# A change to a kernel

A Trainium2 kernel in Tile. Each change is traced through the code before it is run; then its result is given, and at the end why.

## The inputs

From the reference program:

~~~python
D_MODEL = 2048
BATCH = 1
SEQ = 256
DEPTH = 1
MEM_LEN = 256
D_MIX = 2 * D_MODEL
GM_WIDTH = D_MODEL // 2 * 2 // 2 * 2 // 2
GM_WIDTH = D_MIX // 2
GM_GROUPS = 4
GM_CHUNK = 128
SSM_WIDTH = D_MIX - GM_WIDTH
SSM_HEADDIM = 64
SSM_HEADS = SSM_WIDTH // SSM_HEADDIM
SSM_GROUPS = 8
SSM_STATE = 128
SSM_CONV = 4
SSM_CHUNK = 128
SSM_CONV_CH = SSM_WIDTH + 2 * SSM_GROUPS * SSM_STATE
IN_COLS = 2 * GM_WIDTH + SSM_WIDTH + SSM_CONV_CH + SSM_HEADS
XA_HEADS = 4
XA_HEADDIM = D_MODEL // XA_HEADS
D_FF = 5632
EPS = 1e-6
kernel_name = "hybrid_gmlp_ssd_macaron_memxattn"
_drawn_inputs = setup_inputs
def setup_inputs(seed: int = 0) -> dict:
    key = jax.random.key(seed)
    ks = jax.random.split(key, 32)
    f32 = jnp.float32
    def nrm(k, shape, scale):
        return jax.random.normal(k, shape, f32) * scale
    def gain(k, shape):
        return 1.0 + 0.1 * jax.random.normal(k, shape, f32)
    L = DEPTH
    dt0 = jnp.exp(jax.random.uniform(ks[12], (L, SSM_HEADS), f32) * (np.log(0.1) - np.log(0.001)) + np.log(0.001))
    dt_bias = dt0 + jnp.log(-jnp.expm1(-dt0))
    return {
        "x": nrm(ks[0], (BATCH, SEQ, D_MODEL), 1.0),
        "mem": nrm(ks[1], (BATCH, MEM_LEN, D_MODEL), 1.0),
        "ffn1_norm": gain(ks[2], (L, D_MODEL)),
        "ffn1_w_gu": nrm(ks[3], (L, D_MODEL, 2 * D_FF), D_MODEL ** -0.5),
        "ffn1_w_down": nrm(ks[4], (L, D_FF, D_MODEL), D_FF ** -0.5),
        "mix_norm": gain(ks[5], (L, D_MODEL)),
        "w_in": nrm(ks[6], (L, D_MODEL, IN_COLS), D_MODEL ** -0.5),
        "gm_v_norm": gain(ks[7], (L, GM_WIDTH)),
        "gm_w_s": nrm(ks[8], (L, GM_GROUPS, GM_CHUNK, GM_CHUNK), GM_CHUNK ** -0.5),
        "gm_b_s": gain(ks[9], (L, GM_GROUPS, GM_CHUNK)),
        "ssm_conv_w": nrm(ks[10], (L, SSM_CONV, SSM_CONV_CH), SSM_CONV ** -0.5),
        "ssm_conv_b": nrm(ks[11], (L, SSM_CONV_CH), 0.02),
        "ssm_dt_bias": dt_bias,
        "ssm_a_log": jnp.log(jax.random.uniform(ks[13], (L, SSM_HEADS), f32, 1.0, 16.0)),
        "ssm_d": gain(ks[14], (L, SSM_HEADS)),
        "ssm_norm": gain(ks[15], (L, SSM_WIDTH)),
        "w_out": nrm(ks[16], (L, D_MIX, D_MODEL), D_MIX ** -0.5),
        "xa_norm": gain(ks[17], (L, D_MODEL)),
        "mem_norm": gain(ks[18], (L, D_MODEL)),
        "xa_w_q": nrm(ks[19], (L, D_MODEL, D_MODEL), D_MODEL ** -0.5),
        "xa_w_kv": nrm(ks[20], (L, D_MODEL, 2 * D_MODEL), D_MODEL ** -0.5),
        "xa_w_o": nrm(ks[21], (L, D_MODEL, D_MODEL), D_MODEL ** -0.5),
        "ffn2_norm": gain(ks[22], (L, D_MODEL)),
        "ffn2_w_gu": nrm(ks[23], (L, D_MODEL, 2 * D_FF), D_MODEL ** -0.5),
        "ffn2_w_down": nrm(ks[24], (L, D_FF, D_MODEL), D_FF ** -0.5),
        "final_norm": gain(ks[25], (D_MODEL,)),
    }
def setup_inputs(seed=0):
    import zlib
    import numpy as np
    out = dict(_drawn_inputs(seed))
    spreads = {}
    factors = {'ssm_conv_b': 3.972, 'xa_norm': 7.312, 'mem_norm': 5.096, 'ffn2_norm': 6.719}
    for name, (base, spread) in spreads.items():
        noise = np.random.default_rng([zlib.crc32(name.encode()), seed]).standard_normal(out[name].shape)
        drawn = base * np.exp(spread * noise) if base else spread * noise
        out[name] = __import__('jax').numpy.asarray(drawn.astype(out[name].dtype))
    for name, factor in factors.items():
        out[name] = (out[name] * factor).astype(out[name].dtype)
    return out
~~~

## The kernel

This version passes the check below. Parts that the changes do not touch are left out, as marked.

~~~python
from contextlib import ExitStack
import concourse.bass as bass
import concourse.tile as tile
from concourse import mybir
from concourse.masks import make_identity
from concourse._compat import with_exitstack
F32 = mybir.dt.float32
F32R = mybir.dt.float32r
U16 = mybir.dt.uint16
AF = mybir.ActivationFunctionType
ALU = mybir.AluOpType
AX = mybir.AxisListType
PSUM = bass.MemoryType.PSUM
DRAM = bass.MemoryType.DRAM
P = 128
D = 2048
S = 256
NT = S // P
DFF = 5632
GM = 2048
SSM = 2048
HEADS = 32
HD = 64
GROUPS = 8
REP = HEADS // GROUPS
CONV = 4
XH = 4
XD = D // XH
EPS = 1e-6
BIG = 3.0e38
NC = 512
KG = 4
KP = 2
LOG1P_TERMS = 9
C_FFN1, C_MIX, C_SSM, C_XA, C_MEM, C_FFN2 = (16 * i for i in range(6))
C_CW = 96
C_CB = C_CW + 128
C_GB = C_CB + 32
N_COLS = C_GB + 4
@with_exitstack
def hybrid_layer(ctx: ExitStack, tc: tile.TileContext, x, xt, mem, memt, w_gu1, w_dn1, w_in, w_s, w_out,
                 w_q, w_kv, w_o, w_gu2, w_dn2, cols, rows, gm_vn, fin, out):
    nc = tc.nc
    const = ctx.enter_context(tc.tile_pool(name="const", bufs=1))
    wraw = ctx.enter_context(tc.tile_pool(name="wraw", bufs=3))
    whigh = ctx.enter_context(tc.tile_pool(name="whigh", bufs=3))
    wlow = ctx.enter_context(tc.tile_pool(name="wlow", bufs=2))
    wsum = ctx.enter_context(tc.tile_pool(name="wsum", bufs=1))
    wshigh = ctx.enter_context(tc.tile_pool(name="wshigh", bufs=1))
    wslow = ctx.enter_context(tc.tile_pool(name="wslow", bufs=1))
    big = ctx.enter_context(tc.tile_pool(name="big", bufs=12))
    tmp = ctx.enter_context(tc.tile_pool(name="tmp", bufs=6))
    small = ctx.enter_context(tc.tile_pool(name="small", bufs=2))
    mm = ctx.enter_context(tc.tile_pool(name="mm", bufs=8, space=PSUM))
    dram = ctx.enter_context(tc.tile_pool(name="dram", bufs=1, space=DRAM))
    steps, put_off = [0], []
    def pe(ins):
        return tc.keep_in_program_order(ins)
    def matmul(out, lhsT, rhs, start=False, stop=False):
        return pe(nc.tensor.matmul(out, lhsT=lhsT, rhs=rhs, start=start, stop=stop))
    def transpose(out, in_, identity):
        return pe(nc.tensor.transpose(out=out, in_=in_, identity=identity))
    def later(fn, by=1, bankless=False):
        put_off.append((steps[0] + by, len(put_off), fn, bankless))
    def step(shut=False, of=1):
        steps[0] += of
        for job in sorted(put_off, key=lambda j: j[:2]):
            if job[0] <= steps[0] and (job[3] or not shut):
                put_off.remove(job)
                job[2]()
    def slot(shape, dtype, name):
        return big.tile(shape, dtype, name=name, tag="slot")
    def half_k(dtype, name):
        return tmp.tile([P, NC], dtype, name=name, tag="t2k")
    def side(name):
        return mm.tile([P, NC], F32, name=name, tag="bank")
    h = [const.tile([P, NT, NC], F32, name=f"h{n}") for n in range(4)]
    x_v = x.rearrange("(t p) d -> p t d", p=P)
    def x_load(i, queue=nc.sync):
        c = i * KP * P
        queue.dma_start(out=h[c // NC][:, :, c % NC:c % NC + KP * P], in_=x_v[:, :, c:c + KP * P])
    def turned_load(w, i, queue, to=None):
        to = half_k(F32, "turned").rearrange("p (k s) -> p k s", k=KP) if to is None else to
        queue.dma_start(out=to, in_=w[i * KP * P:(i + 1) * KP * P, :].rearrange("(k p) s -> p k s", p=P))
        return to
    x_turned = {0: turned_load(xt, 0, nc.scalar)}
    col = const.tile([P, N_COLS], F32, name="col")
    nc.sync.dma_start(out=col[:, :C_MIX], in_=cols[:, :C_MIX])
    x_turned[2] = turned_load(xt, 2, nc.scalar)
    warm = const.tile([P, 1], F32, name="warm")
    nc.vector.memset(warm, 0.0)
    nc.scalar.activation(warm, warm, AF.Silu)
    rowb = const.tile([P, 3, HEADS], F32, name="rowb")
    ident = const.tile([P, P], F32, name="ident")
    make_identity(nc, ident)
    ones = const.tile([P, P], F32, name="ones")
    nc.gpsimd.memset(ones, 1.0)
    neghalf = const.tile([P, NT], F32, name="neghalf")
    nc.gpsimd.memset(neghalf, -0.5)
    pair = const.tile([2 * HEADS, HEADS], F32, name="pair")
    nc.gpsimd.tensor_tensor(out=pair, in0=ident[:2 * HEADS, :HEADS], in1=ident[:2 * HEADS, HEADS:2 * HEADS], op=ALU.add)
    PLAIN = {(0, 0): 0, (0, 1): 1, (1, 0): 2, (1, 1): 3}
    FOR_SUMS = {(0, 0): 0, (1, 0): 1, (1, 1): 2, (0, 1): 3}
    def behind(instructions):
        order = ExitStack()
        for ins in instructions:
            order.enter_context(tc.issue_after(ins))
        return order
    last_load = []
    def from_dram(lined=True, **kw):
        with behind(last_load if lined and planned else ()):
            ins = nc.sync.dma_start(**kw).ins
        if lined:
            last_load[:] = [ins]
    def load(w, r0, cs, at, fine=False):
        raw = wraw.tile([P, 2 * KP, NC], F32, name="raw")
        rows = w[r0:r0 + KP * P, :]
        if at is PLAIN and cs[1] == cs[0] + NC:
            from_dram(out=raw.rearrange("p (k j) n -> p k j n", j=2), in_=rows[:, cs[0]:cs[0] + 2 * NC].rearrange(
                "(k p) (j n) -> p k j n", p=P, j=2))
# ... lines 121 to 135 left out
    def plan(w, r0, cs, kinds, order=None):
        for i in order or range(len(kinds)):
            planned.append((w, r0 + i * KP * P, cs, FOR_SUMS if kinds[i] == "S" else PLAIN))
    def weights(w, r0, cs, at):
        key = id(w), r0, cs
        raw = ready.pop(key) if key in ready else load(w, r0, cs, at)
        if planned and planned[0][0] is w and planned[0][1:3] == (r0, cs):
            planned.pop(0)
            for item in planned[:2]:
                if (id(item[0]), *item[1:3]) not in ready:
                    ready[id(item[0]), item[1], item[2]] = load(*item)
        return raw
    last_cast = []
    def high(pool, x, n):
        t = pool.tile([P, 2 * KP, NC], F32R, name="hi")
        with behind(last_cast):
            last_cast[:] = [nc.scalar.copy(out=t[:, :n], in_=x[:, :n]).ins]
        return t
    last_split = []
    def split_op(**kw):
        with behind(last_split):
            last_split[:] = [nc.vector.tensor_tensor(**kw).ins]
    def low(pool, x, hi, n):
        t = pool.tile([P, 2 * KP, NC], F32R, name="lo")
        split_op(out=t[:, :n], in0=x[:, :n], in1=hi[:, :n].bitcast(F32), op=ALU.subtract)
        return t
    def split(raw, fine=False):
        if not fine:
            hi = high(whigh, raw, 2 * KP)
            return hi, low(wlow, raw, hi, 2 * KP)
        hi = whigh.tile([P, 2 * KP, NC], F32R, name="hi")
        lo = wlow.tile([P, 2 * KP, NC], F32R, name="lo")
        for b in range(2 * KP):
            nc.scalar.copy(out=hi[:, b], in_=raw[:, b])
            split_op(out=lo[:, b], in0=raw[:, b], in1=hi[:, b].bitcast(F32), op=ALU.subtract)
        return hi, lo
    def split_sums(raw):
        t = wsum.tile([P, 4, NC], F32, name="sum")
        split_op(out=t[:, 0:2], in0=raw[:, 0:3:2], in1=raw[:, 3:4].broadcast_to([P, 2, NC]), op=ALU.add)
        split_op(out=t[:, 2], in0=t[:, 0], in1=raw[:, 2], op=ALU.add)
        split_op(out=t[:, 3], in0=t[:, 2], in1=raw[:, 1], op=ALU.add)
        hi = high(whigh, raw, 3)
        lo = low(wlow, raw, hi, 3)
        thi = high(wshigh, t, 4)
        tlo = low(wslow, t, thi, 4)
        return [(hi[:, i], lo[:, i]) for i in range(3)] + [(thi[:, i], tlo[:, i]) for i in range(4)]
    def proj_tok(w, r0, xts, cs, evac, kts=D // P):
        n = kts // KP
        ps = {}
        for i in range(n):
# ... lines 186 to 189 left out
            for t, k in order:
                if t not in ps:
                    ps[t] = [side("acc") for _ in range(2)]
                kt = i * KP + k
                xt = xts[kt // KG][:, kt % KG, :]
                xh, xl = xt[:, t * P:(t + 1) * P], xt[:, S + t * P:S + (t + 1) * P]
                first, last = kt == 0, kt == n * KP - 1
# ... lines 197 to 204 left out
    SOWN = {"m2": (2, 1), "m3": (7, 2), "m4": (3, 6)}
    SHARED = {"m1": (0, 0), "m6": (6, 5), "m5": (5, 3), "m7": (4, 4)}
    HOME = {(0, 0): "m2", (0, 1): "m3", (1, 0): "m4", (1, 1): "c11"}
    def tokens(x, k, t=None):
        f, n = (0, NT) if t is None else (t, 1)
        if len(x.shape) == 4:
            return tuple(x[:, i, 2 * k + f:2 * k + f + n].rearrange("p f s -> p (f s)") for i in range(2))
        return tuple(x[:, k, i * S + f * P:i * S + (f + n) * P] for i in range(2))
    def proj_sum(w, r0, xps, kinds, cs, mid, evac, order=None, fine=0, by_token=False):
# ... lines 214 to 218 left out
        def product(name, pairs, stop):
            start = name not in banks
            if start:
                banks[name] = side("acc")
            seq = [x for ah, al, bh, bl in pairs for x in ((ah, bh), (ah, bl), (al, bh))]
            for m, (a, b) in enumerate(seq):
                matmul(banks[name], a, b, start=start and m == 0, stop=stop and m == len(seq) - 1)
        def last_two():
            splits = []
# ... lines 228 to 238 left out
        for m, i in enumerate(order):
            end = m == n - 1
            if by_token and m == n - 2:
                assert kinds[i] == kinds[order[-1]] == "C"
                last_two()
# ... lines 244 to 246 left out
            if sums:
# ... lines 248 to 252 left out
                for name in names:
                    f, b = {**SOWN, **SHARED}[name]
                    product(name, [(x[:, 0, f], x[:, 1, f], *parts[b])],
                            m == s_at[-1] if name in SHARED else end)
                    if m == s_at[-1] and name == "m7":
                        mid([banks[k] for k in ("m1", "m6", "m5", "m7")])
            else:
# ... lines 260 to 265 left out
                for a, ((t, j), ks) in enumerate(turns):
                    name = HOME[t, j]
                    product(name, [(*tokens(x, k, t), hi[:, 2 * k + j], lo[:, 2 * k + j]) for k in ks],
                            m == (c_at[-1] if name == "c11" else n - 1))
                    if end and ks[-1] == KP - 1:
                        evac(t, j, banks[name])
                    if a == len(turns) // 2 - 1:
# ... lines 273 to 276 left out
    def proj_feat(w, xts, n0):
        ps = {}
        n = D // P // (2 * KP)
        for i in range(n):
            raw = wraw.tile([P, 2 * KP, NC], F32, name="raw")
# ... lines 282 to 287 left out
            for a in range(0, len(order), 4):
                for w_part in (hi, lo):
                    for k, c in order[a:a + 4]:
                        kt = 2 * i * KP + k
                        if c not in ps:
                            ps[c] = side("acc")
                        xt = xts[kt // KG][:, kt % KG, :]
                        w_kc = w_part[:, k, c * P:(c + 1) * P]
                        if w_part is hi:
# ... lines 297 to 301 left out
    def sum_sq(ss, src):
        junk = half_k(F32, "junk")
        return nc.scalar.activation(junk, src, AF.Square, accum_out=ss)
    def rstd_of(ss, name):
        n = ss.shape[1]
        r = small.tile([P, n], F32, name=f"rstd_{name}", bufs=1)
        ms = small.tile([P, n], F32, name="ms")
        nc.vector.tensor_reduce(out=ms, in_=ss, axis=AX.X, op=ALU.add)
        nc.vector.tensor_scalar(out=ms, in0=ms, scalar1=1.0 / D, scalar2=EPS, op0=ALU.mult, op1=ALU.add)
        nc.gpsimd.tensor_tensor(out=r, in0=ms, in1=neghalf[:, :n], op=ALU.pow)
        return r
    def write_planes(srcs, n=NC):
        planes = dram.tile([len(srcs) * P, 2, n], U16, name="planes", tag="planes", bufs=4)
        for t, src in enumerate(srcs):
            halves = tmp.tile([P, 2 * n], U16, name="halves", tag="t2k")
            nc.scalar.copy(out=halves.rearrange("p (b n) -> p b n", b=2),
                           in_=src.bitcast(U16).rearrange("p (n b) -> p b n", b=2))
            nc.gpsimd.dma_start(out=planes[t * P:(t + 1) * P].rearrange("p b n -> p (b n)"), in_=halves)
        return planes
    def read_turned(to, planes, c0, n, lined=False):
        from_dram(lined, out=to, in_=planes[:, :, c0:c0 + n].rearrange("s b n -> (s b) n"), transpose=True)
    def turn_over(srcs, by, put, lined=False):
        planes = write_planes(srcs)
        def fetch(q):
            to = half_k(F32, "turned")
            read_turned(to.bitcast(U16).rearrange("p (k s) -> p k s", k=KP), planes, q * P, KP * P, lined)
            later(lambda: put(to.rearrange("p (k s) -> p k s", k=KP), q), by=by[1], bankless=True)
        for q in (0, 2):
            later(lambda q=q: fetch(q), by=by[0] + (0 if lined else q / 4), bankless=True)
    def in_turn(src, last, op, c0=None):
        if not src.tensor.name.startswith("turned") or c0 is not None and c0 < C_MIX:
            return op()
        with behind(last):
            ins = op()
        last[:] = [ins.ins]
        return ins
    def to_operand(srcs, dst, q, c0=None, of=None):
        of = q if of is None else of
        if isinstance(srcs, list):
            ps = side("tpose").rearrange("p (k s) -> p k s", k=2)
            for k in range(2):
                for t in range(NT):
                    transpose(out=ps[:, k, t * P:(t + 1) * P],
                              in_=srcs[t][:, (of + k) * P:(of + k + 1) * P], identity=ident)
        else:
            ps = srcs
        if c0 is None:
            hi = in_turn(ps, last_cast, lambda: nc.scalar.copy(out=dst[:, q:q + 2, :S], in_=ps))
# ... lines 350 to 353 left out
            for k in range(2):
                hi = in_turn(ps, last_cast, lambda k=k: nc.scalar.activation(
                    dst[:, q + k, :S], ps[:, k, :], AF.Copy, scale=scs[k]), c0)
            for k in range(2):
                lo = in_turn(ps, last_split, lambda k=k: nc.vector.scalar_tensor_tensor(
                    out=dst[:, q + k, S:], in0=ps[:, k, :], scalar=scs[k], in1=dst[:, q + k, :S].bitcast(F32),
                    op0=ALU.mult, op1=ALU.subtract), c0)
        return hi.ins, lo.ins
    def operand_later(srcs, to, name, c0=None, by=1):
        def half(q):
            if q == 0:
                to.append(slot([P, KG, 2 * S], F32R, name))
            return to_operand(srcs, to[at], q, c0)
        at = len(to) + sum(1 for o in owed if o is to)
        owed.append(to)
        def first():
            owed.remove(to)
            assert len(to) == at
            half(0)
            later(lambda: half(2), by=0)
        later(first, by)
    def operand_turned(srcs, to, name, c0=None, by=(1, 4), lined=False):
        at = len(to) + sum(1 for o in owed if o is to)
        owed.append(to)
        def put(src, q):
            if q == 0:
                owed.remove(to)
                assert len(to) == at
                to.append(slot([P, KG, 2 * S], F32R, name))
            to_operand(src, to[at], q, c0)
        turn_over(srcs, by, put, lined)
    owed = []
    class Pieces(dict):
        def __init__(self, kinds, name, donor=None):
            self.kinds, self.name, self.half, self.made, self.donor = kinds, name, None, {}, donor
            self.due = 0
        def add(self, srcs, q, c0):
            return self.put(len(self), srcs, q, c0)
        def home(self, at):
            kind, donor = self.kinds[at], self.donor
            if self.half is None and donor is not None and len(donor) == len(donor.kinds):
                self.half, donor.half = donor.half, None
            if kind == "S":
                dst = slot([P, 2, 8, P], F32R, self.name + "s")
            elif self.half is None:
                two = slot([P, 2, KP, 2 * S], F32R, self.name)
                dst, self.half = two[:, 0], two[:, 1]
            else:
                dst, self.half = self.half, None
            self[at] = dst
            return dst
        def put(self, at, srcs, q, c0):
            dst = self.home(at)
            if self.kinds[at] == "C":
                self.made[at] = to_operand(srcs, dst, 0, c0, q)
                return
            if isinstance(srcs, list):
                ps = side("tpose").rearrange("p (f s) -> p f s", f=4)
                for f in range(4):
                    k, t = divmod(f, 2)
                    transpose(out=ps[:, f], in_=srcs[t][:, (q + k) * P:(q + k + 1) * P], identity=ident)
            else:
                ps = srcs.rearrange("p k (t s) -> p (k t) s", t=NT)
            self.made[at] = self.sums(dst, ps, None if c0 is None else c0 + q)
        def sums(self, dst, ps, c0=None):
            in_sbuf = ps.tensor.name.startswith("turned")
            if not in_sbuf or c0 is not None:
                a = half_k(F32, "forms").rearrange("p (f s) -> p f s", f=4)
            if in_sbuf and c0 is None:
                a = ps
            elif c0 is None:
                nc.scalar.copy(out=a, in_=ps)
            else:
                for k in range(2):
                    in_turn(ps, last_cast, lambda k=k: nc.scalar.activation(
                        a[:, 2 * k:2 * k + 2], ps[:, 2 * k:2 * k + 2], AF.Copy, scale=col[:, c0 + k:c0 + k + 1]), c0)
            b = half_k(F32, "forms").rearrange("p (f s) -> p f s", f=4)
            in_turn(ps, last_split, lambda: nc.vector.tensor_tensor(
                out=b[:, 0:2], in0=a[:, 1:2].broadcast_to([P, 2, P]), in1=a[:, 0:4:3], op=ALU.subtract), c0)
            nc.vector.tensor_tensor(out=b[:, 2], in0=a[:, 0], in1=b[:, 1], op=ALU.subtract)
            nc.vector.tensor_tensor(out=b[:, 3], in0=a[:, 2], in1=b[:, 2], op=ALU.subtract)
            for x, f0, f1 in ((a, 0, 4), (b, 4, 8)):
                hi = in_turn(x, last_cast, lambda: nc.scalar.copy(out=dst[:, 0, f0:f1], in_=x))
                lo = nc.vector.tensor_tensor(out=dst[:, 1, f0:f1], in0=x, in1=dst[:, 0, f0:f1].bitcast(F32),
                                             op=ALU.subtract)
            return hi.ins, lo.ins
        def turn_later(self, srcs, by, c0=None, at=None, lined=False):
            if at is None:
                at = self.due
                self.due += 2
            turn_over(srcs, by, lambda to, q: self.put(at + q // 2, to, q, c0), lined)
        def later(self, srcs, c0=None, by=1):
            for q in (0, 2):
                later(lambda q=q: self.add(srcs, q, c0), by)
    class Normed:
        def __init__(self, name, c0, kinds=None, bys=None, stats_by=3):
            self.bys, self.stats_by = bys, stats_by
            self.name, self.c0 = name, c0
            self.xts = [] if kinds is None else Pieces(kinds, f"xp_{name}")
            self.ss = small.tile([P, NT, 4], F32, name=f"ss_{name}", bufs=1)
        def chunk(self, n, by=1):
            srcs = [h[n][:, t, :] for t in range(NT)]
            if n < 2 and not isinstance(self.xts, Pieces):
                operand_turned(srcs, self.xts, f"xt_{self.name}{n}", self.c0 + n * KG, (2.5 + 1.5 * n, 2.5))
                self.stats(n)
            elif isinstance(self.xts, Pieces):
                for i in (2 * n, 2 * n + 1):
                    later(lambda i=i: self.xts.put(i, srcs, i % 2 * KP, self.c0 + n * KG),
                          self.bys.get(i, by))
                later(lambda: self.stats(n), self.stats_by)
            else:
                operand_later(srcs, self.xts, f"xt_{self.name}{n}", self.c0 + n * KG, by)
                self.stats(n)
        def stats(self, n):
            for t in range(NT):
                sum_sq(self.ss[:, t, n:n + 1], h[n][:, t, :])
            if n == 3:
                self.rstd = rstd_of(self.ss, self.name)
    def axpy(y, a, x):
        return nc.vector.scalar_tensor_tensor(out=y, in0=x, scalar=a, in1=y, op0=ALU.mult, op1=ALU.add)
    def parts_of(banks):
        m1, m6, m5, m7 = banks
        a, z, y, y2 = (half_k(F32, "part") for _ in range(4))
        nc.scalar.copy(out=a, in_=m1)
        total(z, m6, a, ALU.subtract)
        total(y, m5, z)
        total(z, m7, z)
        total(y2, m7, y)
        return a, y, z, y2
    def add_sum(w, r0, xps, kinds, order, scale, done=None, each=None, by_token=False):
        for n in (0, 2):
            def mid(banks):
                m1, m6, m5, m7 = banks
                a, v, y = (half_k(F32, "part") for _ in range(3))
                nc.scalar.copy(out=a, in_=m1)
                total(v, m6, a, ALU.subtract)
                axpy(h[n][:, 0, :], scale, a)
                total(y, m5, v)
                total(v, m7, v)
                axpy(h[n + 1][:, 0, :], scale, y)
                total(y, m7, y)
                axpy(h[n][:, 1, :], -scale, v)
                axpy(h[n + 1][:, 1, :], scale, y)
            def evac(t, j, ps):
                ins = axpy(h[n + j][:, t, :], scale, ps)
                if each is not None:
                    each(n + j, t, ins)
            proj_sum(w, r0, xps, kinds[n // 2], (n * NC, (n + 1) * NC), mid, evac, order,
                     by_token=by_token and n == 2)
            if done is not None:
                done(n)
                done(n + 1)
    def total(out, a, b, op=ALU.add):
        nc.vector.tensor_tensor(out=out, in0=a, in1=b, op=op)
    GU_KINDS, GU_ORDER = "CSCSCSCC", [0, 2, 1, 4, 3, 6, 5, 7]
    FIRST_KINDS, FIRST = "CCCCCSCC", [0, 2, 4, 6, 1, 3, 5, 7]
    DN_KINDS = {5: ("CCSCSCSCCC", None), 6: ("CCCCSCCSCCSS", [0, 1, 4, 2, 7, 3, 5, 10, 6, 11, 8, 9])}
    def ffn(nrm, w_gu, w_dn, done=None, each=None, fine=0, by_token=False):
        for c_from, c_to in ((0, 5), (5, 11)):
            kinds, turn = DN_KINDS[c_to - c_from]
            hts = Pieces(kinds, "hid", nrm.xts)
            for c in range(c_from, c_to):
                m = {}
                gs = []
                def mid(banks):
                    m["m1"], m["y"], m["z"], m["y2"] = parts_of(banks)
                def evac(t, j, ps):
                    g, u = (m["z"], m["y2"]) if t else (m["m1"], m["y"])
                    if j == 0:
                        total(g, ps, g, ALU.subtract if t else ALU.add)
                        nc.scalar.activation(g, g, AF.Silu, scale=nrm.rstd[:, t:t + 1])
                        return
                    total(u, ps, u)
                    nc.vector.scalar_tensor_tensor(out=g, in0=u, scalar=nrm.rstd[:, t:t + 1], in1=g,
                                                   op0=ALU.mult, op1=ALU.mult)
                    gs.append(g)
                if c == 0:
                    proj_sum(w_gu, 0, nrm.xts, FIRST_KINDS, (c * NC, DFF + c * NC), mid, evac, FIRST, fine)
                else:
                    proj_sum(w_gu, 0, nrm.xts, GU_KINDS, (c * NC, DFF + c * NC), mid, evac, GU_ORDER)
                hts.turn_later(gs, (1, 4))
            last = c_to == 11
            add_sum(w_dn, c_from * NC, hts, (kinds, kinds), turn, 0.5, done if last else None, each if last else None,
                    last and by_token)
    BYS = {4: 1, 6: 1.5, 5: 2.5, 7: 3}
    n1 = Normed("ffn1", C_FFN1, GU_KINDS)
    def first_load(i, fine=False):
        ready[id(w_gu1), i * KP * P, (0, DFF)] = load(w_gu1, i * KP * P, (0, DFF), PLAIN, fine)
    first_load(0, True)
    first_load(2, True)
    x_turned[4] = turned_load(xt, 4, nc.sync)
    first_load(4, True)
    def x_operand(i, then=None):
        n1.xts.put(i, x_turned.pop(i), i % 2 * KP, n1.c0 + i // 2 * KG)
        if then is not None:
            x_turned[then] = turned_load(xt, then, nc.sync)
    def h_fetch(n):
        with behind(last_split):
            nc.vector.memset(h[n][:, :, 0:NC:KP * P], 0.0)
        for i in (2 * n, 2 * n + 1):
            x_load(i, nc.gpsimd)
    idle = const.tile([P, S], F32, name="idle")
    nc.vector.memset(idle, 0.0)
    def keep_busy(n):
        ps = side("idle")
        for i in range(n):
            matmul(ps[:, :S], idle[:, :P], idle, start=True, stop=True)
    keep_busy(5)
    x_operand(0)
    for i, then, by in ((2, 6, 0.5), (4, 1, 1), (6, 3, 2), (1, 5, 3), (3, 7, 4), (5, None, 5), (7, None, 6)):
        later(lambda i=i, then=then: x_operand(i, then), by=by)
    for n in range(4):
        later(lambda n=n: h_fetch(n), by=2.5 + n)
    for n in range(4):
        later(lambda n=n: n1.stats(n), by=5.5 + n / 2)
    def late_loads():
        with behind(n1.xts.made[7]):
            nc.vector.memset(col[:, C_MIX:], 0.0)
            nc.vector.memset(rowb, 0.0)
        nc.gpsimd.dma_start(out=col[:, C_MIX:], in_=cols[:, C_MIX:])
        nc.gpsimd.dma_start(out=rowb, in_=rows.rearrange("(o r) h -> o r h", o=1).broadcast_to([P, 3, HEADS]))
    later(late_loads, by=12)
    nx = Normed("mix", C_MIX)
    ffn(n1, w_gu1, w_dn1, nx.chunk, fine=3)
    misc = wsum.tile([P, 4, NC], F32, name="sum").rearrange("p a n -> p (a n)")
# ... lines 579 to 581 left out
    misc2 = wshigh.tile([P, 4, NC], F32, name="hi").rearrange("p a n -> p (a n)")
# ... lines 583 to 590 left out
    def spread_rstd():
        rb_ps = side("rb")
        for t in range(NT):
            diag = half_k(F32, "diag")
            nc.vector.tensor_scalar(out=diag[:, :P], in0=ident, scalar1=rstd[:, t:t + 1], scalar2=None, op0=ALU.mult)
            matmul(rb_ps[:, t * P:(t + 1) * P], ones, diag[:, :P], start=True, stop=True)
        nc.scalar.copy(out=rstd_b, in_=rb_ps[:, :S])
    later(spread_rstd, by=3)
    PAD = CONV - 1
# ... lines 600 to 603 left out
    def gather(ps):
        xis = []
        for q in range(2):
            low_terms = half_k(F32, "lows").rearrange("p (c s) -> p c s", c=2)
            for i in range(2):
                xi = xin[turn[0] % len(xin)]
                turn[0] += 1
                nc.scalar.copy(out=low_terms[:, i], in_=ps[2 * q + i][:, S:])
                nc.vector.tensor_tensor(out=xi[:, PAD:], in0=ps[2 * q + i][:, :S], in1=low_terms[:, i], op=ALU.add)
                xis.append(xi)
        return xis
    def conv_silu(xi, ct, out_):
        nc.vector.tensor_tensor(out=xi[:, PAD:], in0=xi[:, PAD:], in1=rstd_b, op=ALU.mult)
        acc = half_k(F32, "cacc")[:, :S]
        for k in range(CONV):
            wk = col[:, C_CW + k * 32 + ct:C_CW + k * 32 + ct + 1]
            if k == 0:
                nc.scalar.activation(acc, xi[:, :S], AF.Copy, scale=wk)
            else:
                nc.vector.scalar_tensor_tensor(out=acc, in0=xi[:, k:k + S], scalar=wk, in1=acc,
                                               op0=ALU.mult, op1=ALU.add)
        nc.scalar.activation(out_, acc, AF.Silu, bias=col[:, C_CB + ct:C_CB + ct + 1])
    raw_dt = wraw.tile([P, KG, NC], F32, name="raw")
    raw_dt = raw_dt[:, 0, :].rearrange("p (k h) -> p k h", h=HEADS)
    nc.sync.dma_start(out=raw_dt, in_=w_in[:, DT0:DT0 + HEADS].rearrange("(k p) h -> p k h", p=P))
    def raw_dts():
        wd = whigh.tile([P, 2 * KP, NC], F32R, name="hi").rearrange("p a n -> p (a n)")[:, :2 * NC]
        wd = wd.rearrange("p (k h) -> p k h", h=2 * HEADS)
        nc.scalar.copy(out=wd[:, :, :HEADS], in_=raw_dt)
        nc.vector.tensor_tensor(out=wd[:, :, HEADS:], in0=raw_dt, in1=wd[:, :, :HEADS].bitcast(F32), op=ALU.subtract)
        pdt = side("dt")
        for k in range(D // P):
            matmul(pdt[:2 * HEADS, :], wd[:, k, :], nx.xts[k // KG][:, k % KG, :],
                   start=(k == 0), stop=(k == D // P - 1))
        dtf = half_k(F32, "dtf")
        nc.scalar.copy(out=dtf[:2 * HEADS, :], in_=pdt[:2 * HEADS, :])
        later(lambda: make_dt(dtf))
    def make_dt(dtf):
# ... lines 642 to 649 left out
        sp = [small.tile([P, NT, HEADS], F32, name=f"sp{i}", bufs=1) for i in range(3)]
        ex = small.tile([P, NT + 1, HEADS], F32, name="ex", bufs=1)
# ... lines 652 to 672 left out
    dt = small.tile([P, NT, HEADS], F32, name="dt", bufs=1)
    cum = small.tile([P, NT, HEADS], F32, name="cum", bufs=1)
    ecum = small.tile([P, HEADS], F32, name="ecum", bufs=1)
    cum_rows = dram.tile([NT, HEADS * P], F32, name="cum_rows")
    def make_cum(dta):
        cts = []
        for t in range(NT):
            cps = side("cps")
            matmul(cps[:HEADS, :P], dta[:, t, :], upper, start=True, stop=True)
            ct = half_k(F32, "cumt")
            nc.scalar.copy(out=ct[:HEADS, :P], in_=cps[:HEADS, :P])
            nc.gpsimd.dma_start(out=cum_rows[t].rearrange("(h l) -> h l", h=HEADS), in_=ct[:HEADS, :P])
            cts.append(ct)
        later(lambda: cum_tokens(cts))
    def cum_tokens(cts):
        for t in range(NT):
            cps = side("cps")
            transpose(out=cps[:, :HEADS], in_=cts[t][:HEADS, :P], identity=ident[:HEADS, :HEADS])
            nc.vector.tensor_copy(out=cum[:, t, :], in_=cps[:, :HEADS])
        nc.scalar.activation(ecum, cum[:, 1, :], AF.Exp)
    y = [slot([P, HEADS, HD], F32, f"y{t}") for t in range(NT)]
    def x_tokens(c, i0, xf):
        planes = write_planes([xf[:, i, :] for i in range(2)], S)
        def fetch(t):
            h0 = (c * 4 + i0) * 2
            read_turned(y[t][:, h0:h0 + 4, :].bitcast(U16).rearrange("p h d -> p (h d)"), planes, t * P, P)
        for t in range(NT):
            later(lambda t=t: fetch(t), by=1, bankless=True)
    for c in range(4):
        xis = gather(proj_feat(w_in, nx.xts, X0 + c * NC))
        if c == 0:
            later(raw_dts)
# ... lines 705 to 711 left out
    def b_tokens(q):
        planes = dram.tile([P, 2, NC], U16, name="planes", tag="planes", bufs=4)
        halves = tmp.tile([P, 2 * NC], U16, name="halves", tag="t2k")
        halves_v = halves.rearrange("p (b g n) -> p b g n", b=2, g=4)
        for g in range(4):
            nc.scalar.copy(out=halves_v[:, :, g, :],
                           in_=bt[:, q * 4 + g, :P].bitcast(U16).rearrange("p (n b) -> p b n", b=2))
        nc.gpsimd.dma_start(out=planes.rearrange("p b n -> p (b n)"), in_=halves)
        later(lambda: read_turned(btok[:, q * 4:q * 4 + 4, :].bitcast(U16), planes, 0, NC), by=1, bankless=True)
    for c in range(4):
        xis = gather(proj_feat(w_in, nx.xts, B0 + c * NC))
        dst = bt if c < 2 else ctr
        for i in range(4):
# ... lines 725 to 727 left out
    def per_head(ap, n):
        return ap.unsqueeze(2).broadcast_to([P, ap.shape[1], n])
    dend = small.tile([P, HEADS], F32, name="dend", bufs=1)
    scan = {}
    def scan_start(t, j):
        if j == 0:
            scan["xdt"] = scan[f"xdt{t}"] = xdt = slot([P, HEADS, HD], F32, "xdt")
            nc.vector.tensor_tensor(out=xdt, in0=y[t], in1=per_head(dt[:, t, :], HD), op=ALU.mult)
            nc.vector.tensor_tensor(out=y[t], in0=y[t], in1=per_head(rowb[:, 2, :], HD), op=ALU.mult)
        dec = slot([P, 16, P], F32, "dec")
        nc.gpsimd.dma_start(
            out=dec.rearrange("p h l -> p (h l)"),
            in_=cum_rows[t:t + 1, j * 16 * P:(j + 1) * 16 * P].broadcast_to([P, 16 * P]))
        later(lambda: scan_decay(t, j, dec), by=1.5)
    def scan_decay(t, j, dec):
# ... lines 743 to 749 left out
        for i in range(4):
            matmul(sc[:, i, :], bt[:, j * 4 + i, t * P:(t + 1) * P], ctr[:, j * 4 + i, t * P:(t + 1) * P],
                   start=True, stop=True)
        dec4 = dec.rearrange("p (g r) l -> p g r l", r=REP)
        nc.vector.tensor_tensor(out=dec4, in0=dec4, in1=sc.unsqueeze(2).broadcast_to([P, 4, REP, P]),
                                op=ALU.mult)
        scan["dec"] = dec
    def scan_apply(t, j):
        dec, xdt = scan["dec"], scan["xdt"]
        for q in range(2):
            yp = side("yp").rearrange("p (h d) -> p h d", d=HD)
            for i in range(8):
                hh = q * 8 + i
                matmul(yp[:, i, :], dec[:, hh, :], xdt[:, j * 16 + hh, :], start=True, stop=True)
            ys = y[t][:, j * 16 + q * 8:j * 16 + q * 8 + 8, :]
            nc.vector.tensor_tensor(out=ys, in0=yp, in1=ys, op=ALU.add)
        if j == 0:
            return
        if t == 0:
            nc.scalar.activation(dend, dend, AF.Exp)
            nc.vector.tensor_tensor(out=xdt, in0=xdt, in1=per_head(dend, HD), op=ALU.mult)
            later(scan_states, by=2)
        else:
            for q in range(4):
                yo = side("yo")
                for i in range(2):
                    g = q * 2 + i
                    matmul(yo[:, i * S:(i + 1) * S], ctr[:, g, P:], scan["states"][:, g, :], start=True, stop=True)
                tq = half_k(F32, "yoff").rearrange("p (h d) -> p h d", d=HD)
                nc.vector.tensor_tensor(out=tq, in0=yo.rearrange("p (h d) -> p h d", d=HD),
                                        in1=per_head(ecum[:, q * 8:q * 8 + 8], HD), op=ALU.mult)
                ys = y[t][:, q * 8:q * 8 + 8, :]
                nc.vector.tensor_tensor(out=ys, in0=ys, in1=tq, op=ALU.add)
    def scan_states():
        scan["states"] = states = wslow.tile([P, GROUPS, REP * HD], F32, name="lo")
        xdt = scan["xdt0"]
        for q in range(4):
            st = side("st").rearrange("p (g d) -> p g d", g=2)
            for i in range(2):
                g = q * 2 + i
                matmul(st[:, i, :], btok[:, g, :], xdt[:, g * REP:(g + 1) * REP, :], start=True, stop=True)
            nc.any.tensor_copy(out=states[:, q * 2:q * 2 + 2, :], in_=st)
    nc.gpsimd.dma_start(out=wst, in_=w_s.rearrange("g s t -> s g t"))
    nc.gpsimd.affine_select(out=wst, in_=wst, pattern=[[0, 4], [1, P]], compare_op=ALU.is_ge, fill=0.0,
                            base=0, channel_multiplier=-1)
    v = [slot([P, 4, NC], F32, f"v{t}") for t in range(NT)]
    ss_v = small.tile([P, NT, 4], F32, name="ss_v", bufs=1)
    for i, (by, to) in enumerate(((3, 8), (8, 12), (14, 18.5), (18.5, 23))):
        later(lambda i=i: scan_start(i // 2, i % 2), by=by)
        later(lambda i=i: scan_apply(i // 2, i % 2), by=to)
    OUT_KINDS = "CCCCSCSC", "SCSCSCSC"
    OUT_TURNS = "CCCCCCSC" + OUT_KINDS[1], OUT_KINDS[0] + OUT_KINDS[1]
    XA_KINDS, MEM_KINDS, O_KINDS = "CCCCCSCS", "CCCCCCSS", "CCCSCSCC"
    XA_ORDER, MEM_ORDER = [0, 1, 2, 5, 3, 7, 4, 6], [0, 1, 2, 6, 3, 7, 4, 5]
    for c0 in (V0, U0, Z0):
        for c in (c0, c0 + 2 * NC):
            plan(w_in, 0, (c, c + NC), "C" * 8)
    for n in (0, 2):
        plan(w_out, 0, (n * NC, (n + 1) * NC), OUT_TURNS[n // 2])
    for w, c0, kinds, order in ((w_q, 0, XA_KINDS, XA_ORDER), (w_kv, 0, MEM_KINDS, MEM_ORDER), (w_kv, D, MEM_KINDS, MEM_ORDER)):
        for hd in (0, 2):
            plan(w, 0, (c0 + hd * XD, c0 + (hd + 1) * XD), kinds, order)
    for n in (0, 2):
        plan(w_o, 0, (n * NC, (n + 1) * NC), O_KINDS)
    for c in (0, 2):
        def evac(t, ps):
            for j in range(2):
                nc.scalar.activation(v[t][:, c + j, :], ps[j], AF.Gelu_apprx_tanh, scale=rstd[:, t:t + 1])
                sum_sq(ss_v[:, t, c + j:c + j + 1], v[t][:, c + j, :])
        proj_tok(w_in, 0, nx.xts, (V0 + c * NC, V0 + (c + 1) * NC), evac)
    wss = []
    def mixed_weights():
        rstd_v = rstd_of(ss_v, "v")
        for t in range(NT):
            w1 = half_k(F32, "wss").rearrange("p (g t) -> p g t", g=4)
            nc.vector.tensor_scalar(out=w1, in0=wst, scalar1=rstd_v[:, t:t + 1], scalar2=None, op0=ALU.mult)
            wss.append(w1)
    def make_mixed(g):
        wn = half_k(F32, "wn")
        nc.gpsimd.dma_start(out=wn, in_=gm_vn[:, g * NC:(g + 1) * NC].broadcast_to([P, NC]))
        for t in range(NT):
            mx = side("mixed")
            matmul(mx, wss[t][:, g, :], v[t][:, g, :], start=True, stop=True)
            nc.vector.tensor_tensor(out=v[t][:, g, :], in0=mx, in1=wn, op=ALU.mult)
    mixed_weights()
    for g in range(4):
        later(lambda g=g: make_mixed(g), by=2 + g)
    ats = Pieces(OUT_KINDS[0], "at")
    for c in (0, 2):
        gss = [[], []]
        def evac(t, ps):
            for j in range(2):
                g = half_k(F32, "gate")
                nc.scalar.activation(g, ps[j], AF.Gelu_apprx_tanh, scale=rstd[:, t:t + 1])
                nc.vector.scalar_tensor_tensor(out=g, in0=v[t][:, c + j, :],
                                               scalar=col[:, C_GB + c + j:C_GB + c + j + 1],
                                               in1=g, op0=ALU.add, op1=ALU.mult)
                gss[j].append(g)
        proj_tok(w_in, 0, nx.xts, (U0 + c * NC, U0 + (c + 1) * NC), evac)
        for j in range(2):
            ats.turn_later(gss[j], (5 + j, 1 + (j == 0)), lined=True)
    ss_m = small.tile([P, NT, 4], F32, name="ss_m", bufs=1)
    for c in (0, 2):
        def evac(t, ps):
            for j in range(2):
                g = half_k(F32, "gate")
                nc.scalar.activation(g, ps[j], AF.Silu, scale=rstd[:, t:t + 1])
                ys = y[t][:, (c + j) * 8:(c + j + 1) * 8, :].rearrange("p h d -> p (h d)")
                nc.vector.tensor_tensor(out=ys, in0=ys, in1=g, op=ALU.mult)
                sum_sq(ss_m[:, t, c + j:c + j + 1], ys)
        proj_tok(w_in, 0, nx.xts, (Z0 + c * NC, Z0 + (c + 1) * NC), evac)
    rstd_m = rstd_of(ss_m, "m")
    mts = Pieces(OUT_KINDS[1], "mt")
    def m_operand(c):
        gs = []
        for t in range(NT):
            ys = y[t][:, c * 8:c * 8 + 8, :].rearrange("p h d -> p (h d)")
            nc.vector.tensor_scalar(out=ys, in0=ys, scalar1=rstd_m[:, t:t + 1], scalar2=None, op0=ALU.mult)
            gs.append(ys)
        mts.later(gs, C_SSM + c * KG)
    for c in range(4):
        later(lambda c=c: m_operand(c), by=1 + c)
    na = Normed("xa", C_XA, XA_KINDS, {4: 1, 6: 1, 5: 1.5, 7: 2}, 8)
    class Both:
        made = {}
        def __getitem__(self, i):
            return ats[i] if i < 8 else mts[i - 8]
    add_sum(w_out, 0, Both(), OUT_TURNS, None, 1.0, na.chunk)
    def split_to(dst, src):
        nc.scalar.copy(out=dst[:, :, :S], in_=src)
        nc.vector.tensor_tensor(out=dst[:, :, S:], in0=src, in1=dst[:, :, :S].bitcast(F32), op=ALU.subtract)
    def prep_mem():
        ss_mem = small.tile([P, NT, 4], F32, name="ss_mem", bufs=1)
        for t in range(NT):
            m_t = slot([P, 4, NC], F32, f"mem{t}")
            nc.gpsimd.dma_start(out=m_t.rearrange("p c n -> p (c n)"), in_=mem[t * P:(t + 1) * P, :])
            for c in range(4):
                nc.scalar.activation(m_t[:, c, :], m_t[:, c, :], AF.Square, accum_out=ss_mem[:, t, c:c + 1])
        turned = []
        for half in range(2):
            two = slot([P, 4, KP, S], F32, "memturned")
            for i in range(4):
                turned_load(memt, half * 4 + i, nc.gpsimd, two[:, i])
                turned.append(two[:, i])
        return turned, rstd_of(ss_mem, "mem")
    def heads(w, xps, kinds, order, c, take):
        parts = {}
        def mid(banks):
            parts.update(enumerate(parts_of(banks)))
        def evac(t, j, ps):
            x = parts[2 * t + j]
            total(x, ps, x, ALU.subtract if (t, j) == (1, 0) else ALU.add)
            take(j, t, x)
        proj_sum(w, 0, xps, kinds, (c, c + XD), mid, evac, order)
    qts, kts, mem_ts = [], [], Pieces(MEM_KINDS, "memt")
    def by_head(to, name, scale=None):
        got = {}
        def take(j, t, x):
            got[j, t] = x
            if scale is not None:
                nc.scalar.mul(x, x, scale[:, t:t + 1])
            if t == 1:
                operand_later([got[j, 0], got[j, 1]], to, name, by=1 + j / 2)
        return take
    for hd in (0, 2):
        heads(w_q, na.xts, XA_KINDS, XA_ORDER, hd * XD, by_head(qts, "qt"))
        if hd == 0:
            mem_turned, rstd_mem = prep_mem()
        for at, by in (((0, 2), (1, 2), (2, 6), (3, 6.5), (4, 7), (5, 7.5)), ((6, 1), (7, 2)))[hd // 2]:
            later(lambda at=at: mem_ts.put(at, mem_turned[at], at % 2 * KP, C_MEM + at // 2 * KG), by=by)
    lscale = small.tile([P, NT], F32, name="lscale", bufs=1)
    nc.gpsimd.tensor_scalar(out=lscale, in0=na.rstd, scalar1=float(XD) ** -0.5, scalar2=None, op0=ALU.mult)
    pts = []
    def attend(hd, kt):
        lg = side("logits").rearrange("p (t m) -> p t m", t=NT)
        for t in range(NT):
            for i in range(4):
                qh, ql = qts[hd][:, i, t * P:(t + 1) * P], qts[hd][:, i, S + t * P:S + (t + 1) * P]
                matmul(lg[:, t, :], qh, kt[:, i, :S], start=(i == 0), stop=False)
                matmul(lg[:, t, :], qh, kt[:, i, S:])
                matmul(lg[:, t, :], ql, kt[:, i, :S], start=False, stop=(i == 3))
        mx = small.tile([P, NT], F32, name="mx")
        nc.vector.tensor_reduce(out=mx, in_=lg, axis=AX.X, op=ALU.max)
        nc.vector.scalar_tensor_tensor(out=mx, in0=mx, scalar=-1.0, in1=lscale, op0=ALU.mult, op1=ALU.mult)
        pr = half_k(F32, "probs").rearrange("p (t m) -> p t m", t=NT)
        sm = small.tile([P, NT], F32, name="sm")
        for t in range(NT):
            nc.scalar.activation(pr[:, t, :], lg[:, t, :], AF.Exp, bias=mx[:, t:t + 1], scale=lscale[:, t:t + 1],
                                 accum_out=sm[:, t:t + 1])
        nc.vector.reciprocal(out=sm, in_=sm)
        for t in range(NT):
            nc.vector.tensor_scalar(out=pr[:, t, :], in0=pr[:, t, :], scalar1=sm[:, t:t + 1], scalar2=None, op0=ALU.mult)
        later(lambda: turn_probs(hd, pr), by=1.5)
    def turn_probs(hd, pr):
        tps = side("tpose").rearrange("p (m s) -> p m s", m=2)
        for m in range(2):
            for t in range(NT):
                transpose(out=tps[:, m, t * P:(t + 1) * P], in_=pr[:, t, m * P:(m + 1) * P], identity=ident)
        if hd % 2 == 0:
            pts.append(slot([P, 2, 2, 2 * S], F32R, "pts"))
        split_to(pts[hd // 2][:, hd % 2], tps)
    for hd in (0, 2):
        heads(w_kv, mem_ts, MEM_KINDS, MEM_ORDER, hd * XD, by_head(kts, "kt", rstd_mem))
        for j in range(2):
            later(lambda hd=hd + j: attend(hd, kts[hd]), by=2 + j / 2)
    ots = Pieces(O_KINDS, "ot")
    def weigh(hd, vv, q):
        op = side("o").rearrange("p (k s) -> p k s", k=2)
        for k in range(2):
            fs = slice((q * 2 + k) * P, (q * 2 + k + 1) * P)
            for m in range(NT):
                pt = pts[hd // 2][:, hd % 2, m, :]
                matmul(op[:, k, :], vv[:, m, 0, fs], pt[:, :S], start=(m == 0), stop=False)
                matmul(op[:, k, :], vv[:, m, 0, fs], pt[:, S:])
                matmul(op[:, k, :], vv[:, m, 1, fs], pt[:, :S], start=False, stop=(m == NT - 1))
        at = len(ots)
        dst = ots.home(at)
        if O_KINDS[at] == "C":
            split_to(dst, op)
        else:
            ots.sums(dst, op.rearrange("p k (t s) -> p (k t) s", t=NT))
    for hd in (0, 2):
        vvs = [slot([P, 2, 2, XD], F32R, "vv") for _ in range(2)]
        def take(j, m, x):
            nc.scalar.mul(vvs[j][:, m, 0, :], x, rstd_mem[:, m:m + 1])
            nc.vector.scalar_tensor_tensor(out=vvs[j][:, m, 1, :], in0=x, scalar=rstd_mem[:, m:m + 1],
                                           in1=vvs[j][:, m, 0, :].bitcast(F32), op0=ALU.mult, op1=ALU.subtract)
# ... lines 977 to 982 left out
    ss_f = small.tile([P, NT, 4], F32, name="ss_f", bufs=1)
    o_v = out.rearrange("(t p) d -> p t d", p=P)
    fws, pre = {}, {}
    def finish(n, t, added):
# ... lines 987 to 992 left out
        if n == 2:
            pre[t] = small.tile([P, 1], F32, name=f"pre{t}", bufs=1)
# ... lines 995 to 998 left out
        r = small.tile([P, 1], F32, name=f"rstd_f{t}", bufs=1)
        ms = small.tile([P, 1], F32, name="ms")
        nc.vector.tensor_scalar(out=ms, in0=ss_f[:, t, 3:4], scalar1=1.0 / D, scalar2=pre[t], op0=ALU.mult, op1=ALU.add)
        nc.gpsimd.tensor_tensor(out=r, in0=ms, in1=neghalf[:, :1], op=ALU.pow)
        for m in (2, 0, 3, 1):
            o = h[m][:, t, :]
            if m < 2:
                nc.scalar.mul(o, o, r)
            elif m == 2:
                nc.vector.tensor_scalar(out=o, in0=o, scalar1=r, scalar2=None, op0=ALU.mult)
            else:
                nc.vector.scalar_tensor_tensor(out=o, in0=o, scalar=r, in1=fws[m], op0=ALU.mult, op1=ALU.mult)
            queue = nc.sync if m > 1 else nc.scalar if t else nc.gpsimd
            queue.dma_start(out=o_v[:, t, m * NC:(m + 1) * NC], in_=o)
    ffn(n2, w_gu2, w_dn2, each=finish, by_token=True)
    assert not put_off
def kernel(**inputs):
# ... lines 1016 to 1019 left out
    def per_partition(v):
        return np.ascontiguousarray(v.reshape(-1, P).T)
# ... lines 1022 to 1033 left out
    args = {k: nc.dram_tensor(f"in_{k}", v.shape, mybir.dt.from_np(v.dtype), kind="ExternalInput").ap()
            for k, v in arrays.items()}
    out = nc.dram_tensor("out_0", (S, D), F32, kind="ExternalOutput").ap()
# ... lines 1037 to 1041 left out
~~~

## The check

Each version is built for the chip and then run in the instruction-level simulator with its race detector on. The run must end, and the outputs must be finite and agree with the reference within bounds. A version can fail by a data race, a semaphore race, a deadlock, NaN or inf, wrong values, a read of memory that it has not written, or a refusal by the build. The simulator fills memory that was never written with NaN and refuses most reads of bytes that still belong to an earlier tile. Tile gives a tile its slot at its first write; tiles of one tag take their slots in the order in which the code first writes them, while other ready work may be reordered; a deadlock over slots is found when the kernel is built.

## Change 1, to the kernel above

~~~diff
--- before.py
+++ after.py
@@ -456,6 +456,9 @@
             if n < 2 and not isinstance(self.xts, Pieces):
                 operand_turned(srcs, self.xts, f"xt_{self.name}{n}", self.c0 + n * KG, (2.5 + 1.5 * n, 2.5))
                 self.stats(n)
+            elif n < 2 and self.name == "xa":
+                self.xts.turn_later(srcs, (5 + 1.5 * n, 1.5), self.c0 + n * KG, 2 * n, lined=True)
+                later(lambda: self.stats(n), self.stats_by)
             elif isinstance(self.xts, Pieces):
                 for i in (2 * n, 2 * n + 1):
                     later(lambda i=i: self.xts.put(i, srcs, i % 2 * KP, self.c0 + n * KG),
@@ -866,9 +869,9 @@
             ys = y[t][:, c * 8:c * 8 + 8, :].rearrange("p h d -> p (h d)")
             nc.vector.tensor_scalar(out=ys, in0=ys, scalar1=rstd_m[:, t:t + 1], scalar2=None, op0=ALU.mult)
             gs.append(ys)
-        mts.later(gs, C_SSM + c * KG)
+        mts.turn_later(gs, (4 + c * 0.75, 0.9), C_SSM + c * KG, 2 * c, lined=True)
     for c in range(4):
-        later(lambda c=c: m_operand(c), by=1 + c)
+        later(lambda c=c: m_operand(c), by=1 + c / 4, bankless=True)
     na = Normed("xa", C_XA, XA_KINDS, {4: 1, 6: 1, 5: 1.5, 7: 2}, 8)
     class Both:
         made = {}
~~~

### Trace

1. The diff in order.
 - `Normed.chunk`: for `xa` with n < 2, pieces 2n and 2n+1 go through `turn_later` (tags `planes`, `t2k`, sync queue) instead of `put` from `h` by PE transposes. The statistics job stays at `stats_by`.
 - `m_operand`: `mts.later` becomes `mts.turn_later(gs, (4 + c * 0.75, 0.9), C_SSM + c * KG, 2 * c, lined=True)`.
 - The m jobs move to `1 + c / 4` and become bankless.

2. Arguments. The signature is `turn_later(self, srcs, by, c0=None, at=None, lined=False)`, so c0 = 32, 36, 40, 44 and at = 0, 2, 4, 6. The callback is `self.put(at + q // 2, to, q, c0)`: q = 0 fills piece at, q = 2 fills at + 1. An S piece uses `c0 + q`. A C piece passes of = q, as the removed path did. The columns agree. For xa, c0 is 48 or 52 and at is 0 or 2.

3. Are the m pieces ready when `Both` reads them? Count whole steps from the end of Z, assuming one per piece.
 - c=0 runs at 1, fetches at 5, puts at 5.9, met at 6. Piece 8 is read at about turn 8.
 - c=1..3 run at 2. Fetches are due at 6.75, 7.5, 8.25 (met at 7, 8, 9), puts at 8, 9, 10.
 - Reads come at turns 10, 12, 14, so the margins are two, three and four steps.
 Every job in this chain is bankless, so a shut step does not hold one back. The exact `step` calls lie in the omitted part of `proj_sum`; the margin covers a one-step shift.

4. Who writes the bytes behind a fetched tile? `tensor_scalar` scales `ys`. `write_planes` copies its 16-bit halves to `halves`, gpsimd stores them, and `read_turned` reads them back transposed. The Trainium skill (DMA page) says that a dependent DMA needs the earlier one's completion semaphore. Both accesses name the tracked `planes` tile, so that wait is generated. The 16-bit split moves bits without rounding. The rows are 256 tokens × 2 halves, and the output is viewed as U16 `[128, 2, 512]`, matching KP * P = 256 columns per fetch: 512 U16 columns fold to k = 2. It closes.

5. Are two transposing streams in flight? The skill warns of silent corruption across streams. Every `transpose=True` goes through `from_dram` on `nc.sync`: one stream. It closes.

6. `planes` has `bufs=4`, and m writes four `planes` tiles at steps 1 and 2. The `planes` tiles before are the four ats tiles, the last fetched around steps 5 and 6 of the last Z pass. The xa tiles come after the n = 0 pass, when m's reads (steps 5 to 9) are behind. It closes.

7. Can `t2k`, six slots, lock? At step 8 the sorted jobs are the c=2 fetch (7.5), then the c=1 puts (7.9): four `turned` tiles live, and S piece 2 adds two `forms`, six in all. Step 9 repeats this with c=2 and c=3. The c=2 tiles reuse slots of c=0, whose readers were issued at step 6. `mid` takes three tiles at turn 14, after the puts at 10. No wait points backwards.

8. Does lining the sync queue close a cycle? Loads after a transpose wait behind it. A put's cast chained to `last_cast` needs the weight of about its own turn; loads run two items ahead, so that load precedes the transpose in line. For its data the transpose itself needs only earlier copies and stores. No cycle.

9. `big`, 12 slots. ats holds 5 (CCCCSCSC) and mts holds 6. Both `y` tiles now end at the copies of step 2, earlier than before. In n = 2, xa pieces 0,1 take the twelfth slot at 7. Pieces 2,3 need a thirteenth at 9, by when ats pairs (0,1) and (2,3) have been consumed. It closes.

10. xa puts. The n = 0 chunk fetches at 5 and puts at 6.5, met at 7. The n = 1 chunk fetches at 6.5, met at 7, and puts at 8.5, met at 9. Order 0, 1, 2, 3 makes two C pairs, and pieces 4 to 7 follow after n = 2. n = 2 writes only `h[2]` and `h[3]`, so `h[0]` and `h[1]` are final when copied. Statistics still read them unscaled.

11. Operand legality: turned tiles are SBUF F32, and `sums` with a c0 makes its own `forms` copy, the path the first layer takes with real columns. Gains reach ACT and DVE as [P,1] scalars.

12. No fault stands. The riskiest access is piece 8's read at turn 8, closed by its put at `by[1] = 0.9` after the step-5 fetch; the remaining doubt is slot scheduling around lined transposes. A pass is forecast.

Verdict before the run: it passes the check (chance of passing: 84 in 100).

### Result

The version passed the check.

## Why change 1 passed

A near version deadlocked:

~~~text
DeadlockException: Deadlock detected!
Tile forms_9258 (needed by I-9259, InstActivation from kernel.py::428) is waiting for a slot of tag 't2k' of pool 'tmp' (bufs=6); all of that tag's slots are held by turned_9161, turned_9163, turned_9182, turned_9184, turned_9253, turned_9255.
Tile raw_9320 (needed by I-9321, InstDMACopy from kernel.py::112) is waiting for a slot of tag 'raw' (without tag= or offset=, a tile's tag is its name) of pool 'wraw' (bufs=3); all of that tag's slots are held by raw_9186, raw_9216, raw_9290.
If the tiles on a line above must be live at the same time, raise bufs= for their tag or give some of them another tag.
[cut]
~~~

From that version to this one:

~~~diff
--- before.py
+++ after.py
@@ -870,5 +870,5 @@
             nc.vector.tensor_scalar(out=ys, in0=ys, scalar1=rstd_m[:, t:t + 1], scalar2=None, op0=ALU.mult)
             gs.append(ys)
-        mts.turn_later(gs, (4 + c * 0.75, 1.5), C_SSM + c * KG, 2 * c, lined=True)
+        mts.turn_later(gs, (4 + c * 0.75, 0.9), C_SSM + c * KG, 2 * c, lined=True)
     for c in range(4):
         later(lambda c=c: m_operand(c), by=1 + c / 4, bankless=True)
~~~

The riskiest place is tag `t2k`, six slots, as the `mts` chunks are fetched and put. The count takes one whole `step` per piece; those calls are left out. `m_operand` c=0 runs at 1, c=1 to 3 at 2. Fetches run at 5, 7, 8 and 9, two `turned` tiles each.

With `0.9`, puts run at 6, 8, 9 and 10. At 8 the c=2 fetch (due 7.5) comes before the c=1 puts (7.9): four `turned` tiles. Piece 2 is an S, so `sums` writes two `forms`: six. Step 9 is the same for c=2 and c=3.

With `1.5`, the c=1 puts are due 8.5 and run at 9, after the c=3 fetch (8.25). Chunks 1, 2 and 3 then hold six `turned` tiles, and the first `forms` activation finds no slot. No earlier tile can be freed until that put proceeds. The message shows this: `forms_9258`, an InstActivation, against exactly six `turned` tiles, likely those of c=1, 2 and 3. `raw_9320` is likely a follow-on of the stalled put.

The deciding rule, slots given at first write in code order per tag, is the checker's; `bufs=6` is in the code and the message.

On a chip. No chip run of this version is shown, and a pass in the simulator leaves that open.

The trace in hindsight. Step 7 decided it, and its count recounts correctly: four `turned` plus two `forms`.
Step 12 is false in "The riskiest access is piece 8's read": with `1.5` that put still runs at 7, before turn 8; the tight place is piece 2's `forms`.
Step 4 is false in "512 U16 columns fold to k = 2": 256 plane columns fold to k = 2, and 512 is 256 tokens times 2 halves.
Step 6 is false in "steps 5 and 6 of the last Z pass": `5 + j` counts from the end of the last U pass, so, at one step per piece, it is the first Z pass. The close holds.
Steps 3, 6, 7, 9 and 10 rest on left-out `step` calls. The pass settles the doubt over slots in the build.

To carry over. When deferred fetches and puts share a pool tag, replay the jobs by due time rounded up to the step that runs them, and count live tiles plus the consumer's temporaries just before each put. Here a delay of 1.5 instead of 0.9 let one more fetch go ahead of the put.
